# A change to a kernel

A Trainium2 kernel in raw Bass for eight cores. Each change is traced through the code before it is run; then its result is given, and at the end why.

## The inputs

From the reference program:

~~~python
D_MODEL = 1024
BATCH = 8
SEQ = 4096
DEPTH = 1
N_HEADS = 8
HEAD_DIM = 64
D_ATTN = N_HEADS * HEAD_DIM
BLOCK = 256
TOPK = 3
Q_CHUNK = 32
NUM_BUCKETS = 32
MAX_DISTANCE = 128
D_RNN = D_MODEL
RNN_BLOCKS = 16
RNN_BLOCK_DIM = D_RNN // RNN_BLOCKS
CONV_WIDTH = 4
LRU_C = 8.0
D_FF = 4 * D_MODEL
EPS = 1e-6
IN_SPLITS = (D_ATTN, D_ATTN, D_ATTN, D_RNN, D_RNN, D_MODEL, D_MODEL)
D_IN = sum(IN_SPLITS)
kernel_name = "hybrid_moba_rglru_gated_block"
def setup_inputs(seed: int = 0) -> dict:
    key = jax.random.key(seed)
    ks = jax.random.split(key, 20)
    L, D = DEPTH, D_MODEL
    nrm = lambda k, shape, s: jax.random.normal(k, shape, jnp.float32) * s
    u = jax.random.uniform(ks[13], (L, D_RNN), jnp.float32, minval=0.9, maxval=0.999)
    sa = u ** (1.0 / LRU_C)
    lam = jnp.log(sa) - jnp.log1p(-sa)
    return {
        "x": nrm(ks[0], (BATCH, SEQ, D), 1.0),
        "norm1_w": 1.0 + nrm(ks[1], (L, D), 0.02),
        "w_in": nrm(ks[2], (L, D, D_IN), D ** -0.5),
        "b_gate": nrm(ks[3], (L, 2, D), 0.1),
        "q_norm_w": 1.0 + nrm(ks[4], (L, HEAD_DIM), 0.02),
        "k_norm_w": 1.0 + nrm(ks[5], (L, HEAD_DIM), 0.02),
        "rel_bias": nrm(ks[6], (NUM_BUCKETS, N_HEADS), 0.2),
        "conv_w": nrm(ks[7], (L, CONV_WIDTH, D_RNN), CONV_WIDTH ** -0.5),
        "conv_b": nrm(ks[8], (L, D_RNN), 0.02),
        "w_rg_a": nrm(ks[9], (L, RNN_BLOCKS, RNN_BLOCK_DIM, RNN_BLOCK_DIM), RNN_BLOCK_DIM ** -0.5),
        "b_rg_a": nrm(ks[10], (L, D_RNN), 0.1),
        "w_rg_i": nrm(ks[11], (L, RNN_BLOCKS, RNN_BLOCK_DIM, RNN_BLOCK_DIM), RNN_BLOCK_DIM ** -0.5),
        "b_rg_i": nrm(ks[12], (L, D_RNN), 0.1),
        "lru_lambda": lam,
        "w_proj_attn": nrm(ks[14], (L, D_ATTN, D), D_ATTN ** -0.5),
        "w_proj_rnn": nrm(ks[15], (L, D_RNN, D), D_RNN ** -0.5),
        "w_out": nrm(ks[16], (L, D, D), D ** -0.5),
        "norm2_w": 1.0 + nrm(ks[17], (L, D), 0.02),
        "w_ff1": nrm(ks[18], (L, D, D_FF), D ** -0.5),
        "w_ff2": nrm(ks[19], (L, D_FF, D), D_FF ** -0.5),
    }
~~~

## The kernel

This version passes the check below. Parts that the changes do not touch are left out, as marked.

~~~python
import math
import contextlib
import numpy as np
import ml_dtypes
import concourse.bass as bass
import concourse.mybir as mybir
from concourse.bass_utils import run_bass_kernel_spmd
F32 = mybir.dt.float32
BF16 = mybir.dt.bfloat16
AF = mybir.ActivationFunctionType
ALU = mybir.AluOpType
AX = mybir.AxisListType
S, D, NH, DH = 4096, 1024, 8, 64
NT, CH, NCH, TPC = 32, 512, 8, 4
# ... lines 15 to 39 left out
    for nb in range(16):
# ... lines 41 to 68 left out
        kind, s, i = u
# ... lines 70 to 86 left out
        if fs and kind in "XG":
# ... lines 88 to 93 left out
def c_plan():
# ... lines 95 to 99 left out
    def load(what, *key):
        dense.append(("ld", (what,) + key))
# ... lines 102 to 114 left out
    for c in range(NCH):
        for half in range(2):
# ... lines 117 to 138 left out
            for dt in range(8):
# ... lines 140 to 145 left out
                if half == 1:
                    load("st", c, dt)
                    if nx and 1 <= dt < 5:
                        load("x1", c + 1, dt + 3)
    att = []
    pend = []
    for c in range(1, NCH):
        units = [(c, h, kt) for h in range(NH) for kt in range(4 * c + 4)]
        for i, (c_, h, kt) in enumerate(units):
            step = [("S", c, h, kt)]
            pend.append((c, h, kt))
            if len(pend) > 2:
                p = pend.pop(0)
                step.append(("AV",) + p)
                if p[2] == 4 * p[0] + 3:
                    step.append(("ON",) + p[:2])
# ... lines 162 to 168 stand in the diff
                if j % 2 == 0 and j // 2 < 4:
                    if j // 2 > 0:
                        att.append([("MT", c + 1, j // 2 - 1)])
                    att.append([("GM", c + 1, j // 2)])
                if j == 8:
                    att.append([("MT", c + 1, 3)])
    for p in list(pend):
        step = [("AV",) + p]
        if p[2] == 4 * p[0] + 3:
            step.append(("ON",) + p[:2])
        att.append(step)
# ... lines 180 to 183 left out
    done = 0
    j = 0
    later = []
    LATE = {"W1": 5, "O": 5, "GA": 4, "R": 6}
    for kind, key in dense:
# ... lines 189 to 193 left out
        for i in range(n):
# ... lines 195 to 200 left out
            while later and later[0][0] <= done:
                if i > i0:
                    out.append(("mm", kind, key, i0, i))
                    i0 = i
                out.append(later.pop(0)[1])
            done += 1
        out.append(("mm", kind, key, i0, n))
        out.append(("end", kind, key))
        if kind in LATE:
            later.append((done + LATE[kind], ("post", kind, key)))
            later.sort(key=lambda a: a[0])
        if kind == "O":
# ... lines 213 to 219 stand in the diff
    return out
def build_nc(counts=None):
    if counts is None:
# ... lines 223 to 225 left out
def program(counts):
    nc = bass.Bass("TRN2", target_bir_lowering=False)
    def dt_in(name, shape, dt=F32):
        return nc.dram_tensor(name, list(shape), dt, kind="ExternalInput").ap()
    def scr(name, shape, dt):
        return nc.dram_tensor(name, list(shape), dt, kind="Internal").ap()
# ... lines 232 to 236 left out
    wpa_d = dt_in("wpa_p", [128, 4 * D])
# ... lines 238 to 262 left out
    def at(name, off, shape, dt):
        h = nc.alloc_sbuf_tensor_at("s_" + name, [128] + list(shape), dt, offset=BASE + off)
        return h[(slice(None),) * (len(shape) + 1)]
    def ring_at(name, n, off, shape, dt, step):
        return [at("%s%d" % (name, i), off + i * step, shape, dt) for i in range(n)]
    identb = at("identb", 0, [128], BF16)
    pvec = at("pvec", 256, [8, 11], F32)
    nwc = at("nwc", 640, [8], F32)
# ... lines 271 to 274 left out
    qkw = at("qkw", 1024, [1], F32)
    kmBD = at("kmBD", 1088, [4, 2, 16], BF16)
# ... lines 277 to 280 left out
    BT = at("BT", 4928, [NH, 256], BF16)
    stg = ring_at("stg", 4, 9024, [4, 512], F32, 8192)
    qc0 = at("qc0", 54528, [NH, CH], BF16)
    kc0 = at("kc0", 62720, [4, CH], BF16)
    vc0 = at("vc0", 66816, [NH, VW], BF16)
    PTa = ring_at("PTa", 4, 71424, [CH], BF16, 1024)
    otma = at("otma", 75520, [4, 512], BF16)
    hk2 = at("hk2", 79616, [NH, 256], BF16)
    rcpa = at("rcpa", 83712, [4], F32)
    tabx = at("tabx", 83776, [NH], F32)
# ... lines 291 to 296 stand in the diff
    hb = ring_at("hb", 2, 140544, [D], BF16, 2048)
    junk = at("junk", 144640, [D], BF16)
    stat = at("stat", 146688, [4], F32)
    mhalf = at("mhalf", 146752, [16], F32)
    rstd = at("rstd", 146816, [4], F32)
    ssq = [[at("ssq%d%d" % (j, i), 146880 + 64 * (2 * j + i), [8], F32) for i in range(2)] for j in range(2)]
    kms = at("kms", 147136, [4], F32)
    hT = ring_at("hT", 4, 148736, [8, 128], BF16, 2048) + [at("hT4", 206080, [8, 128], BF16)]
    NHT = 5
    wqkv = ring_at("wqkv", 3, 156928, [8, 512], BF16, 8192)
    sq = ring_at("sq", 2, 181504, [512], F32, 2048)
    qa = ring_at("qa", 2, 185600, [512], BF16, 1024)
    ktm = ring_at("ktm", 2, 187648, [512], BF16, 1024)
    kst = ring_at("kst", 2, 197888, [4, 256], BF16, 2048)
    qst = ring_at("qst", 2, 201984, [4, 256], BF16, 2048)
    vst = at("vst", 208128, [NH, VW], BF16)
    wx = ring_at("wx", 4, 9024, [8, 256], BF16, 4096)
    wy = ring_at("wy", 4, 25408, [8, 256], BF16, 4096)
    wbd = ring_at("wbd", 2, 41792, [8, 128], BF16, 2048)
    xr = ring_at("xr", 4, 45952, [CH + 3], F32, 2112)
    cv = ring_at("cv", 4, 54528, [CH], F32, 2048)
    cvb = ring_at("cvb", 4, 62720, [CH], BF16, 1024)
    rr = ring_at("rr", 4, 66816, [CH], F32, 2048)
    ii = ring_at("ii", 4, 75008, [CH], F32, 2048)
    aa = ring_at("aa", 4, 83200, [CH], F32, 2048)
# ... lines 322 to 328 stand in the diff
    NT1 = 4
    t1 = ring_at("t1_", NT1, 189696, [CH], F32, 2048)
    t2 = ring_at("t2_", NT1, 197888, [CH], F32, 2048)
    t1x = ring_at("t1x", 2, 206080, [CH], F32, 2048)
    mst = ring_at("mst", 2, 210176, [CH], BF16, 1024)
# ... lines 334 to 336 left out
    sqt = ring_at("sqt", 2, 41792, [CH], F32, 2048)
    NX1 = 12
    x1T = ring_at("x1T", 4, 45952, [CH], F32, 2048) + ring_at("x1T_", 4, 140544, [CH], F32, 2048) + ring_at("x1T__", 4, 132352, [CH], F32, 2048)
    h2T = at("h2T", 54528, [8, CH], BF16)
    rs2 = at("rs2", 62720, [CH], F32)
    rl = [at("rl0", 64768, [CH], F32), at("rl1", 80640, [CH], F32)]
    qT = [at("qT0", 83200, [NH, CH], BF16), at("qT1", 115968, [NH, CH], BF16)]
# ... lines 344 to 346 left out
    mskT = at("mskT", 79616, [CH], BF16)
# ... lines 348 to 350 left out
    ss = at("ss", 128768, [CH], F32)
    gm = at("gm", 130816, [NH, 16], F32)
    m01 = at("m01", 131328, [NH, 16], F32)
    top8 = at("top8", 131840, [NH, 8], F32)
    maskb = at("maskb", 132096, [128], BF16)
    uT = at("uT", 148736, [16, CH], BF16)
    wsl = [at("wsl%d" % i, o, [4096], BF16) for i, o in enumerate((189696, 165120, 173312, 181504))]
    tr = ring_at("t1r", 2, 197888, [CH], F32, 2048)
    rmr = ring_at("rmr", 2, 201984, [CH], F32, 2048)
    PT = ring_at("PT", 6, 206080, [CH], BF16, 1024)
    banks = [nc.alloc_psum_tensor("bank%d" % i, [128, 512], F32) for i in range(8)]
    bankf = [b[:, :] for b in banks]
    bankb = [b[:, :].bitcast(BF16) for b in banks]
    sems = {}
    now = {}
# ... lines 366 to 373 stand in the diff
    for i in range(4):
        SHARED["wsl_in%d" % i] = "x_in%d" % i
        SHARED["t1_st%d" % i] = "stg_in%d" % i
# ... lines 377 to 384 left out
    def up(name, *key, by=1):
        n = SHARED.get(name, name)
        now[n] = now.get(n, 0) + by
        counts[(name,) + key] = now[n]
        return sem(name), by
    def ev(name, *key):
        return sem(name), last.get((name,) + key, 1)
# ... lines 392 to 399 left out
    def sync_program(e):
        def load_x(t):
            if t >= 4:
                e.wait_ge(*ev("hb", t - 4))
            e.dma_start(out=xs[t % 4], in_=x_d[t]).then_inc(*up("x_in%d" % (t % 4), t, by=16))
# ... lines 405 to 422 left out
        def store_q(t):
            if t >= TPC:
                e.wait_ge(*ev("qcp", t))
                e.dma_start(out=q_s[t // TPC, (t // 2) % 2], in_=qst[(t // 2) % 2]).then_inc(*up("q_st%d" % ((t // 2) % 2), t // 2, by=16))
        def store_k(t):
            e.wait_ge(*ev("kev", t))
            k_ = kst[(t // 2) % 2] if t >= TPC else kc0[:, :, (t - 1) * 128:(t + 1) * 128]
            e.dma_start(out=k_s[t // 2], in_=k_).then_inc(*up("k_st%d" % ((t // 2) % 2), t // 2, by=16))
        def store_v(c):
            e.wait_ge(*ev("vcp", 4 * c + 3))
            e.dma_start(out=v_s[:, c], in_=vc0 if c == 0 else vst).then_inc(*up("v_st", c, by=16))
        def load_h(c):
            for t in range(4 * c, 4 * c + 4):
# ... lines 436 to 454 stand in the diff
                store_q(t - 1)
                store_k(t - 1)
            if t % TPC == 0 and t > TPC:
                store_v(t // TPC - 1)
# ... lines 459 to 462 left out
            if t == 6:
                e.dma_start(out=pvec, in_=pvec_d.rearrange("p (t j) -> p t j", t=8, j=11)).then_inc(*up("vec_in", by=16))
                e.dma_start(out=nwc, in_=nwc_d).then_inc(*up("vec_in", by=16))
                e.dma_start(out=mtab, in_=cm_d.rearrange("p (a b c) -> p a b c", a=2, b=16, c=16)).then_inc(*up("vec_in", by=16))
            if t == 8:
                e.wait_ge(*ev("wrow"))
                e.dma_start(out=scr_w, in_=wrow[0:8, :]).then_inc(*up("scr_st", by=16))
                e.wait_ge(*ev("scr_st"))
                e.dma_start(out=hk2, in_=bass.AP(scr_w.tensor, 0, [[1, 128], [384, NH], [1, 256]])).then_inc(*up("hk_in", by=16))
# ... lines 472 to 480 left out
        for kind, s, i in BU:
# ... lines 482 to 625 left out
    def tensor_program(e):
# ... lines 627 to 636 left out
        def h_tr(t):
# ... lines 638 to 645 left out
        def qkv(t, j):
            b = 1 + na[0] % 4
            na[0] += 1
            where[t, j] = b
            if j == 0 or t < 4:
                e.wait_ge(*ev("hcp", t))
            if t == 0:
                e.wait_ge(*ev("cast_v", j))
                e.wait_ge(*ev("cast_s", j))
            take(b)
            for dt in range(8):
                m = e.matmul(out=bankf[b], lhsT=hT[t % NHT][:, dt, :], rhs=wqkv[j][:, dt, :], start=(dt == 0), stop=(dt == 7))
            m.then_inc(*up(("q_mm", "k_mm", "v_mm")[j], t))
            free[b] = (("mulq", "mulk", "vcp")[j], t)
        def qk_tr(t, j):
            e.wait_ge(*ev(("mulq", "mulk")[j], t))
            take(7)
            src = (qa, ktm)[j][t % 2]
            for hp in range(4):
                m = e.transpose(out=bankb[7][:, hp * 128:(hp + 1) * 128], in_=src[:, hp * 128:(hp + 1) * 128], identity=identb)
            m.then_inc(*up(("q_tr", "k_tr")[j], t))
            free[7] = (("qcp", "kev")[j], t)
# ... lines 668 to 699 left out
        def fin0(qt):
            e.wait_ge(*ev("on0", NH - 1))
# ... lines 702 to 707 left out
        nb = [0]
# ... lines 709 to 712 left out
        def X(s, ct):
# ... lines 714 to 726 left out
        def G(s, m_):
# ... lines 728 to 734 left out
            m.then_inc(*up("ga_mm", s, m_))
            where["g", s, m_] = b
            free[b] = ("g_s", s, m_)
            if s == 0:
                b = bank()
# ... lines 740 to 749 stand in the diff
        def A(s, g):
            for ct in range(4 * g, 4 * g + 4):
                e.wait_ge(*ev("cvb_p", s, ct))
# ... lines 753 to 798 left out
        def att0(n):
            for _ in range(n):
                i = ns[0]
                ns[0] += 1
                if i < 32:
                    s0(*units[i])
                if 1 <= i <= 32:
                    av0(*units[i - 1])
                if 34 <= i < 38:
                    fin0(i - 34)
        for t in range(TPC, NT):
            qkv(t, 0)
            if t > TPC:
                qk_tr(t - 1, 0)
            if t + 1 < NT:
                h_tr(t + 1)
            if t >= 10:
                att0(1)
# ... lines 817 to 826 stand in the diff
            if t == 9:
                for g in range(4):
# ... lines 829 to 845 stand in the diff
                R(s, i)
        nd = [0]
        nsb = [0]
# ... lines 849 to 851 left out
        for p in PLAN:
            what = p[0]
            if what == "S":
# ... lines 855 to 861 left out
                if kt == 0 and h == 0:
# ... lines 863 to 865 left out
                    else:
                        e.wait_ge(*ev("qz"))
# ... lines 868 to 870 left out
                e.matmul(out=bankf[b][:, 0:CH - q0], lhsT=kTr[gi % 2][0:80, o:o + 128], rhs=qT[c % 2][0:80, h, q0:CH], start=True, stop=True).then_inc(*up("s_mm", c, h, kt))
# ... lines 872 to 932 left out
            kind, key, i0, i1 = p[1:]
            for i in range(i0, i1):
# ... lines 935 to 985 left out
                if kind == "W2":
# ... lines 987 to 990 left out
                    if dt == 0:
                        e.wait_ge(*ev("u_p" if i % 3 == 2 else "u_v", c, half, i))
# ... lines 993 to 1000 left out
    def scalar_program(e, where):
        e.wait_ge(*ev("onesf"))
        e.activation(out=tmp8, in_=onesf[:, 0:8], func=AF.Square)
        def x_square(t):
            e.wait_ge(*ev("x_in%d" % (t % 4), t))
            if t > 0:
                e.wait_ge(*ev("xsq", t - 1))
            e.activation(out=junk, in_=xs[t % 4], func=AF.Square, scale=D ** -0.5, accum_out=stat[:, t % 4:t % 4 + 1]).then_inc(*up("xsq", t))
        def h_copy(t):
            e.wait_ge(*ev("h_tr", t))
# ... lines 1011 to 1014 left out
        def qk_square(t, j):
            e.wait_ge(*ev(("q_mm", "k_mm")[j], t))
            if t > 0:
                e.wait_ge(*ev(("redq", "redk")[j], t - 1))
# ... lines 1019 to 1023 left out
        def v_copy(t):
            c, tl = t // TPC, t % TPC
            e.wait_ge(*ev("v_mm", t))
            if t == 0:
                e.wait_ge(*ev("vones"))
            if c >= 2 and tl == 0:
                e.wait_ge(*ev("v_st", c - 1))
            v_ = vc0 if c == 0 else vst
            e.copy(out=v_[:, :, 0:260].rearrange("p h (t e) -> p h t e", t=4)[:, :, tl, 0:64],
                   in_=bankf[where[t, 2]].rearrange("p (a b) -> p a b", a=8, b=64)).then_inc(*up("vcp", t))
        def k_copy(t):
            e.wait_ge(*ev("k_tr", t))
            if t == 0:
                e.wait_ge(*ev("qkw"))
            g, o = (t // 2) % 2, (t % 2) * 128
            if t < TPC:
                dst = kc0[:, :, t * 128:(t + 1) * 128]
            else:
# ... lines 1042 to 1048 stand in the diff
            i = na[0]
            na[0] += 1
            if i >= 32:
                return
            h, kt = i // 4, i % 4
            nq = CH - kt * 128
            e.wait_ge(*ev("bias0", h, kt))
            if i >= 4:
                e.wait_ge(*ev("av0_mm", (i - 4) // 4, kt))
            e.activation(out=PTa[i % 4][:, 0:nq], in_=bankf[6][:, 0:nq], func=AF.Exp).then_inc(*up("ex0", h, kt))
# ... lines 1059 to 1097 left out
        x_square(4)
        qk_square(0, 1)
        qk_square(1, 1)
        h_copy(4)
        qk_square(2, 1)
# ... lines 1103 to 1114 stand in the diff
            if t >= 10:
                exp0()
# ... lines 1117 to 1126 stand in the diff
                e.activation(out=tmp8, in_=pvec[:, :, 7], func=AF.Exp, scale=-1.0).then_inc(*up("sp1"))
                e.wait_ge(*ev("sp1"))
                e.activation(out=tmp8, in_=tmp8, func=AF.Ln, bias=1.0).then_inc(*up("sp2"))
            if t >= 28:
                if t == 28:
                    e.wait_ge(*ev("s0_mm", NH - 1, 3))
# ... lines 1133 to 1138 stand in the diff
            if kind == "Y":
                gelu(s, i)
            if kind == "G":
                e.wait_ge(*ev("ga_mm", s, i))
# ... lines 1143 to 1150 stand in the diff
                    e.wait_ge(*ev("ta_mm", s, ct))
                    if (s, i) != (0, 0):
                        e.wait_ge(*ev("orn_p", *((s, ct - 4) if i else (s - 1, ct + 4))))
# ... lines 1154 to 1171 left out
        for p in PLAN:
# ... lines 1173 to 1185 left out
            if p[0] == "end" and p[1] == "W1":
# ... lines 1187 to 1189 left out
                if n >= 2:
                    f2 = (n - 2) % 16
                    e.wait_ge(*ev("u_p" if f2 % 3 == 2 else "u_v", (n - 2) // 32, (n - 2) // 16 % 2, f2))
                e.activation(out=rl[n % 2], in_=bankf[where["W1", p[2]]], func=AF.Relu).then_inc(*up("relu", c, half, f))
            if p[0] == "post" and p[1] == "O":
# ... lines 1195 to 1206 left out
                e.activation(out=dst, in_=x1T[(c * 8 + dt) % NX1], func=AF.Square, scale=D ** -0.5).then_inc(*up("sqx", c, dt))
            if p[0] == "RS":
                c = p[1]
                e.wait_ge(*ev("nr_mm", c))
                if c > 0:
                    e.wait_ge(*ev("h2T", c - 1, 7))
                e.activation(out=rs2, in_=bankf[where["nr", c]], func=AF.Ln, bias=EPS).then_inc(*up("ln", c))
                e.wait_ge(*ev("ln", c))
                e.activation(out=rs2, in_=rs2, func=AF.Exp, scale=-0.5).then_inc(*up("rs2", c))
    def vector_program(e, where):
        e.memset(ap=onesf, constant=1.0).then_inc(*up("onesf"))
        e.memset(ap=mhalf, constant=-0.5).then_inc(*up("mhalf"))
        e.memset(ap=kmBD.rearrange("p a b c -> p (a b c)"), constant=0.0).then_inc(*up("km0"))
        e.memset(ap=hstate, constant=0.0).then_inc(*up("hst"))
        for h2 in range(2):
            e.memset(ap=qc0.rearrange("p (a e) n -> p a e n", e=2)[(1 - h2) * 64:(2 - h2) * 64, :, h2, :], constant=0.0).then_inc(*up("qc0z"))
        e.memset(ap=tabx[32:33, :], constant=NEG).then_inc(*up("tabx"))
        def h_norm(t):
            e.wait_ge(*ev("rstd", t))
            if t == 0:
                e.wait_ge(*ev("nw_v", 1))
            if t >= 2:
                e.wait_ge(*ev("h_tr", t - 2))
            e.scalar_tensor_tensor(out=hb[t % 2], in0=xs[t % 4], scalar=rstd[:, t % 4:t % 4 + 1], in1=nw, op0=ALU.mult, op1=ALU.mult).then_inc(*up("hb", t))
# ... lines 1231 to 1234 left out
        def red(t, j):
            e.wait_ge(*ev(("sqq", "sqk")[j], t))
            if t >= 2:
                e.wait_ge(*ev(("mulq", "mulk")[j], t - 2))
            e.tensor_reduce(out=ssq[j][t % 2], in_=sq[j].rearrange("p (a b) -> p a b", a=8, b=64), axis=AX.X, op=ALU.add).then_inc(*up(("redq", "redk")[j], t))
        def mul(t, j):
            e.wait_ge(*ev(("rsq", "rsk")[j], t))
            if t >= 2:
                e.wait_ge(*ev(("q_tr", "k_tr")[j], t - 2))
            e.tensor_tensor(out=(qa, ktm)[j][t % 2].rearrange("p (a b) -> p a b", a=8, b=64), in0=bankf[where[t, j]].rearrange("p (a b) -> p a b", a=8, b=64),
                            in1=ssq[j][t % 2].unsqueeze(2).to_broadcast([128, 8, 64]), op=ALU.mult).then_inc(*up(("mulq", "mulk")[j], t))
        def q_copy(t):
            e.wait_ge(*ev("q_tr", t))
            src = bankb[7][:, 0:512].rearrange("p (a b) -> p a b", a=4, b=128)
            if t < TPC:
                if t == 0:
                    e.wait_ge(*ev("qc0z"))
                for h2 in range(2):
                    e.tensor_copy(out=qc0.rearrange("p (a e) n -> p a e n", e=2)[h2 * 64:(h2 + 1) * 64, :, h2, t * 128:(t + 1) * 128],
                                  in_=src[h2 * 64:(h2 + 1) * 64]).then_inc(*up("qcp", t))
                return
            g, o = (t // 2) % 2, (t % 2) * 128
# ... lines 1257 to 1269 stand in the diff
                e.tensor_scalar(out=kmBD[h2 * 64:(h2 + 1) * 64, :, h2, nb], in0=kms[h2 * 64:(h2 + 1) * 64, :], scalar1=1.0 / 256, scalar2=None, op0=ALU.mult).then_inc(*up("km", nb))
        na = [0]
        def att0():
            i = na[0]
            na[0] += 1
            if i < 32:
                h, kt = i // 4, i % 4
                nb_ = min(256, CH - kt * 128)
                e.wait_ge(*ev("s0_mm", h, kt))
                if i == 0:
                    e.wait_ge(*ev("BT", 3))
                e.tensor_tensor(out=bankf[6][:, 0:nb_], in0=bankf[6][:, 0:nb_], in1=BT[:, h, 0:nb_], op=ALU.add).then_inc(*up("bias0", h, kt))
            if 1 <= i <= 32 and i % 4 == 0:
                h = i // 4 - 1
                o4 = bankf[5][:, 0:260].rearrange("p (a b) -> p a b", a=4, b=65)
                e.wait_ge(*ev("av0_mm", h, 3))
                if h > 0:
                    e.wait_ge(*ev("on0", h - 1))
                e.reciprocal(out=rcpa, in_=o4[:, :, 64]).then_inc(*up("rcp0", h))
                e.wait_ge(*ev("rcp0", h))
                e.tensor_tensor(out=otma[:, :, h * 64:(h + 1) * 64], in0=o4[:, :, 0:64], in1=rcpa.unsqueeze(2).to_broadcast([128, 4, 64]), op=ALU.mult).then_inc(*up("on0", h))
            if 34 <= i < 38:
                qt = i - 34
                e.wait_ge(*ev("fin0_tr", qt))
                e.tensor_copy(out=oT0[:, :, qt * 128:(qt + 1) * 128], in_=bankb[5 + qt % 2][:, 0:512].rearrange("p (a b) -> p a b", a=4, b=128)).then_inc(*up("oT0", qt))
        def conv(s, ct):
# ... lines 1296 to 1298 left out
            for j in range(3):
                e.scalar_tensor_tensor(out=cv[r], in0=xr[r][:, j:j + CH], scalar=pvec[:, ct, j:j + 1], in1=cv[r], op0=ALU.mult, op1=ALU.add).then_inc(*(up("conv%d" % j, s, ct) if j < 2 else up("conv_v", s, ct)))
                if j < 2:
                    e.wait_ge(*ev("conv%d" % j, s, ct))
        def gate_mul(s, m):
            e.wait_ge(*ev("r_s", s, m))
            e.wait_ge(*ev("r_mm", s, m))
            e.scalar_tensor_tensor(out=t2[m % NT1], in0=t2[m % NT1], scalar=1.0, in1=bankf[where["o", s, m]], op0=ALU.add, op1=ALU.mult).then_inc(*up("r_v", s, m))
# ... lines 1307 to 1327 left out
        mul(3, 0)
        e.wait_ge(*ev("qk_in"))
        e.scalar_tensor_tensor(out=qkw, in0=qkcol[:, 0:1], scalar=DH ** -0.5, in1=qkcol[:, 1:2], op0=ALU.mult, op1=ALU.mult).then_inc(*up("qkw"))
# ... lines 1331 to 1333 left out
        mul(1, 1)
        q_copy(2)
        red(3, 1)
        q_copy(3)
        mul(2, 1)
        mul(3, 1)
# ... lines 1340 to 1363 stand in the diff
            if t == 9:
                for g in range(4):
                    e.wait_ge(*ev("BT_mm", g))
                    e.tensor_copy(out=BT[:, 2 * g:2 * g + 2, :], in_=bankf[5 + g % 2].rearrange("p (a b) -> p a b", a=2, b=256)).then_inc(*up("BT", g))
            if t == 10:
                e.wait_ge(*ev("vec_in"))
                for jj, src in enumerate((5, 6, 8, 9)):
                    e.tensor_scalar(out=hbias[:, :, jj], in0=pvec[:, :, src], scalar1=0.5, scalar2=None, op0=ALU.mult).then_inc(*up("hbias"))
                e.wait_ge(*ev("sp2"))
# ... lines 1373 to 1383 stand in the diff
                e.scalar_tensor_tensor(out=t1[i % NT1], in0=t1[i % NT1], scalar=1.0, in1=bankf[where["p", 0, i]], op0=ALU.add, op1=ALU.mult).then_inc(*up("pa0_v", i))
            if kind == "A":
                for ct in range(4 * i, 4 * i + 4):
# ... lines 1387 to 1389 left out
                    e.scalar_tensor_tensor(out=ii[r], in0=ii[r], scalar=1.0, in1=cv[r], op0=ALU.add, op1=ALU.mult).then_inc(*up("mid", s, ct))
# ... lines 1391 to 1394 left out
            if kind == "F":
# ... lines 1396 to 1398 left out
                e.tensor_tensor(out=rr[r], in0=ii[r], in1=rr[r], op=ALU.mult).then_inc(*up("drive", s, i))
                e.wait_ge(*ev("drive", s, i))
                if s > 0:
                    e.wait_ge(*ev("hst", s - 1, i))
                e.tensor_tensor_scan(out=ii[r], data0=aa[r], data1=rr[r], initial=hstate[:, i:i + 1], op0=ALU.mult, op1=ALU.add).then_inc(*up("scan", s, i))
                e.wait_ge(*ev("scan", s, i))
# ... lines 1405 to 1412 stand in the diff
                c, h, kt = p[1:]
                q0 = max(0, kt - 4 * c) * 128
                if kt >= 4 * c - 1:
# ... lines 1416 to 1418 left out
                    e.tensor_tensor(out=sl, in0=sl, in1=BT[:, h, b0:b0 + nb_], op=ALU.add).then_inc(*up("bias", c, h, kt))
            if what == "ON":
# ... lines 1421 to 1424 left out
                elif c == 1:
                    e.wait_ge(*ev("orn_p", NCH - 1, 7))
                else:
                    e.wait_ge(*ev("on", c - 1, NH - 1))
# ... lines 1429 to 1432 left out
                e.tensor_tensor(out=otm[:, :, h * 64:(h + 1) * 64], in0=o4[:, :, 0:64], in1=rcp.unsqueeze(2).to_broadcast([128, 4, 64]), op=ALU.mult).then_inc(*up("on", c, h))
            if what == "GM":
# ... lines 1435 to 1437 left out
                if tl > 0:
                    e.wait_ge(*ev("maskb", c, tl - 1))
                elif c > 2:
                    e.wait_ge(*ev("maskb", c - 1, 3))
                e.tensor_tensor(out=gm, in0=bankf[where["gm", c, tl]][:, 0:128].rearrange("p (a b) -> p a b", a=8, b=16),
                                in1=mtab[:, 0, b, :].unsqueeze(1).to_broadcast([128, 8, 16]), op=ALU.add).then_inc(*up("gm_v", c, tl))
                e.wait_ge(*ev("gm_v", c, tl))
                for h in range(NH):
                    e.max(out=top8[:, h, :], in_=gm[:, h, :]).then_inc(*up("top8", c, tl))
                e.wait_ge(*ev("top8", c, tl))
                e.tensor_tensor(out=m01, in0=gm, in1=top8[:, :, 2:3].to_broadcast([128, 8, 16]), op=ALU.is_lt).then_inc(*up("m01", c, tl))
                e.wait_ge(*ev("m01", c, tl))
# ... lines 1450 to 1453 left out
                e.tensor_tensor(out=maskb.rearrange("p (a b) -> p a b", a=8), in0=m01, in1=mtab[:, 1, b, :].unsqueeze(1).to_broadcast([128, 8, 16]), op=ALU.mult).then_inc(*up("maskb", c, tl))
            if what == "MT":
# ... lines 1456 to 1459 left out
                e.tensor_copy(out=mskT[:, tl * 128:(tl + 1) * 128], in_=bankb[where["mt", c, tl]][:, 0:128]).then_inc(*up("mskT", c, tl))
            if what == "FN":
                c, qt = p[1:]
                e.wait_ge(*ev("fin_tr", c, qt))
# ... lines 1464 to 1476 stand in the diff
                e.wait_ge(*ev("tr_in%d" % (m % 2), c, m))
                e.scalar_tensor_tensor(out=tr[m % 2], in0=tr[m % 2], scalar=1.0, in1=bankf[where["GA", p[2]]], op0=ALU.add, op1=ALU.mult).then_inc(*up("pa_v", c, m))
            if what == "post" and p[1] == "GA" and p[2][1] % 2 == 1:
                c, m = p[2]
                e.wait_ge(*ev("pa_v", c, m))
                e.wait_ge(*ev("op_mm", c - 1, 7))
                e.tensor_tensor(out=mT[:, m, :], in0=tr[m % 2], in1=rmr[m % 2], op=ALU.add).then_inc(*up("mT_v", c, m))
            if what == "end" and p[1] == "O":
# ... lines 1485 to 1487 left out
                e.wait_ge(*ev("x1_%d" % (n % NX1), "in", n))
                e.scalar_tensor_tensor(out=x1T[n % NX1], in0=bankf[where["O", p[2]]], scalar=0.5, in1=x1T[n % NX1], op0=ALU.mult, op1=ALU.add).then_inc(*up("op_v", c, dt))
            if what == "sum" and p[2][1] == 7:
                c, dt = p[2]
                e.wait_ge(*ev("sqx", c, dt))
                e.wait_ge(*ev("ss_p", c, 6))
                e.tensor_tensor(out=ss, in0=ss, in1=sqt[dt % 2], op=ALU.add).then_inc(*up("ss", c, 7))
            if what == "post" and p[1] == "W1" and p[2][2] % 3 != 2:
# ... lines 1496 to 1500 left out
                e.tensor_tensor(out=uT[:, f, :], in0=rl[n % 2], in1=rl[n % 2], op=ALU.mult).then_inc(*up("u_v", c, half, f))
            if what == "end" and p[1] == "W2":
# ... lines 1503 to 1505 left out
                e.wait_ge(*(ev("op_v", c, dt) if half == 0 else ev("x1_v", c, 0, dt)))
                e.tensor_tensor(out=x1T[n % NX1], in0=bankf[where["W2", p[2]]], in1=x1T[n % NX1], op=ALU.add).then_inc(*up("x1_v", c, half, dt))
            if what == "post" and p[1] == "R":
                gate_mul(*p[2])
    def gpsimd_program(e, where):
        for v_ in (vc0, vst):
            e.memset(ap=v_.rearrange("p a b -> p (a b)"), constant=1.0).then_inc(*up("vones"))
        e.memset(ap=hist.rearrange("p a b -> p (a b)"), constant=0.0).then_inc(*up("hist0"))
        def x_rstd(t):
            s_ = stat[:, t % 4:t % 4 + 1]
            e.wait_ge(*ev("xsq", t))
            if t >= 4:
                e.wait_ge(*ev("hb", t - 4))
            e.tensor_scalar(out=s_, in0=s_, scalar1=EPS, scalar2=None, op0=ALU.add).then_inc(*up("xeps", t))
            e.wait_ge(*ev("xeps", t))
            if t == 0:
                e.wait_ge(*ev("mhalf"))
            e.tensor_tensor(out=rstd[:, t % 4:t % 4 + 1], in0=s_, in1=mhalf[:, 0:1], op=ALU.pow).then_inc(*up("rstd", t))
        def qk_rstd(t, j):
            s_ = ssq[j][t % 2]
            e.wait_ge(*ev(("redq", "redk")[j], t))
# ... lines 1527 to 1532 stand in the diff
            if s == 0 and ct == 0:
                e.wait_ge(*ev("hist0"))
# ... lines 1535 to 1539 left out
        def tail(s, ct):
# ... lines 1541 to 1548 left out
        for t in range(4):
            x_rstd(t)
        for t in range(4):
            qk_rstd(t, 0)
        x_rstd(4)
        qk_rstd(0, 1)
        qk_rstd(1, 1)
# ... lines 1556 to 1561 stand in the diff
            if p == 1:
                loads.append(("bd", 0))
        loads += [("ga", 0), ("ga", 1)]
        def load(what, p):
            if what == "x":
                e.dma_start(out=wx[p], in_=k8(wr_d[0, p])).then_inc(*up("wxy_in%d" % p, by=16))
            if what == "y":
                e.dma_start(out=wy[p], in_=k8(wr_d[1, p])).then_inc(*up("wxy_in%d" % p, by=16))
            if what == "bd":
                for j in range(2):
                    e.dma_start(out=wbd[j], in_=k8(wbd_d[j])).then_inc(*up("wbd_in", by=16))
# ... lines 1573 to 1589 stand in the diff
                    e.wait_ge(*ev("cast_s", j))
            if t % 2 == 0 and loads:
                load(*loads.pop(0))
            if t >= 28:
                if t == 28:
                    head(0, 0)
                tail(0, t - 28)
                head(0, t - 27)
                if t == 28:
                    for b in range(2):
                        e.wait_ge(*ev("k_st%d" % b, b))
# ... lines 1601 to 1615 stand in the diff
            i = nw_[0]
            nw_[0] += 1
            if i >= 4:
                e.wait_ge(*ev("wc%d" % (i % 4), i - 4))
            e.dma_start(out=wff_s[i], in_=wff_d[i]).then_inc(*up("wc%d" % (i % 4), i, by=16))
        for kind, s, i in BU:
            if kind == "X":
                tail(s, i)
                if (s, i) != (NCH - 1, 7):
                    head(*nx[8 * s + i + 1])
                conv_cast(s, i)
            if kind == "G" and s == 0:
                if i == 0:
                    e.wait_ge(*ev("mulk", NT - 1))
                    e.wait_ge(*ev("k_tr", NT - 1))
# ... lines 1631 to 1638 stand in the diff
                    e.tensor_tensor(out=rr[ct % 4], in0=aa[ct % 4], in1=aa[ct % 4], op=ALU.mult).then_inc(*up("rr_p", s, ct))
                if s == 1 and i == 0:
                    e.dma_start(out=wpo_s[:, 0:4, :], in_=wpa_d.rearrange("p (a b) -> p a b", a=4)).then_inc(*up("wpo0", by=16))
# ... lines 1642 to 1646 left out
            if kind == "F":
# ... lines 1648 to 1652 left out
                elif s == 1:
                    e.wait_ge(*ev("pa0_mm", 7))
                e.tensor_tensor(out=orn[o], in0=ii[i % 4], in1=gq[i % 4], op=ALU.mult).then_inc(*up("orn_p", s, i))
            if kind == "R" and s == 0:
# ... lines 1657 to 1660 left out
                e.tensor_tensor(out=mst[i % 2], in0=t2[i % NT1], in1=t1x[i % 2], op=ALU.add).then_inc(*up("mst_p", i))
        for p in PLAN:
            if p[0] == "post" and p[1] == "W1" and p[2][2] % 3 == 2:
# ... lines 1664 to 1668 left out
                e.tensor_tensor(out=uT[:, f, :], in0=rl[n % 2], in1=rl[n % 2], op=ALU.mult).then_inc(*up("u_p", c, half, f))
            if p[0] == "post" and p[1] == "GA" and p[2][1] % 2 == 0:
                c, m = p[2]
                e.wait_ge(*ev("pa_v", c, m))
                e.wait_ge(*ev("op_mm", c - 1, 7))
                e.tensor_tensor(out=mT[:, m, :], in0=tr[m % 2], in1=rmr[m % 2], op=ALU.add).then_inc(*up("mT_p", c, m))
            if p[0] == "sum" and 1 <= p[2][1] < 7:
                c, dt = p[2]
                e.wait_ge(*ev("sqx", c, dt))
                e.wait_ge(*(ev("ss_p", c, dt - 1) if dt > 1 else ev("sqx", c, 0)))
                e.tensor_tensor(out=ss, in0=ss, in1=sqt[dt % 2], op=ALU.add).then_inc(*up("ss_p", c, dt))
# ... lines 1680 to 1750 left out
~~~

## The check

Each version is built for the chip and then run in the instruction-level simulator with its race detector on. The run must end, and the outputs must be finite and agree with the reference within bounds. A version can fail by a data race, a semaphore race, a deadlock, NaN or inf, wrong values, a read of memory that it has not written, or a refusal by the build. The simulator fills memory that was never written with NaN and refuses most reads of bytes that still belong to an earlier tile.

## Change 1, to the kernel above

~~~diff
--- before.py
+++ after.py
@@ -162,7 +162,7 @@
             att.append(step)
             if c > 1 and i in (4, 6, 8, 10):
                 att.append([("FN", c - 1, (i - 4) // 2)])
-            if c + 1 < NCH and i == (NH - 2) * (4 * c + 4):
+            if c + 1 < NCH and i == 3 * (4 * c + 4):
                 att.append([("QL", c + 1)])
             if c + 1 < NCH and i >= (NH - 2) * (4 * c + 4) + 4:
                 j = i - (NH - 2) * (4 * c + 4) - 4
@@ -213,7 +213,8 @@
             later.append((done + 9, ("sum", kind, key)))
             if key[1] == 7:
                 later.append((done + 15, ("NR", key[0])))
-                later.append((done + 18, ("RS", key[0])))
+                later.append((done + 22, ("RS", key[0])))
+                later += [(done + 26 + 2 * d2, ("HN", key[0], d2)) for d2 in range(8)]
             later.sort(key=lambda a: a[0])
     out += [a[1] for a in later]
     assert j == len(att)
@@ -291,6 +292,7 @@
     Gs = at("Gs", 83840, [384], F32)
     wrow = at("wrow", 85376, [384], BF16)
     Js = at("Js", 86144, [128], BF16)
+    kscr = at("kscr", 87040, [4, 128], F32)
     oT0 = at("oTa", 132352, [4, CH], BF16)
     xs = ring_at("xs", 2, 124160, [D], F32, 4096) + [at("xs2", 189696, [D], F32), at("xs3", 193792, [D], F32)]
     nw = at("nw", 136448, [D], F32)
@@ -322,7 +324,7 @@
     gq = ring_at("gq", 4, 91392, [CH], F32, 2048)
     hTb = ring_at("hTb", 2, 99584, [TPC, 8, 128], BF16, 8192) + [at("hTb2", 140544, [TPC, 8, 128], BF16)]
     wga = ring_at("wga", 4, 115968, [8, 256], BF16, 4096)
-    wps = ring_at("wps", 2, 136448, [4, 256], BF16, 2048)
+    wps = ring_at("wps", 2, 136448, [4, 256], BF16, 2048) + ring_at("wps_", 2, 140544, [4, 256], BF16, 2048)
     orn = ring_at("orn", 8, 148736, [CH], BF16, 1024) + ring_at("orn_", 8, 132352, [CH], BF16, 1024)
     wgr = ring_at("wgr", 4, 156928, [8, 256], BF16, 8192)
     wpr = ring_at("wpr", 4, 161024, [8, 256], BF16, 8192)
@@ -366,8 +368,8 @@
     last = dict(counts)
     SHARED = {"s_mm": "q_mm", "av_mm": "k_mm", "w2_mm": "v_mm", "op_mm": "q_tr", "fin_tr": "k_tr", "w1_mm": "h_tr", "nr_mm": "nwb_mm", "gm_mm": "s0_mm", "mk_tr": "av0_mm",
               "pa_mm": "fin0_tr", "ex": "hcp", "relu": "vcp", "ln": "kev", "rs2": "xsq", "sqx": "sqq", "on": "on0", "rcp": "rcp0", "oT": "oT0", "bias": "bias0", "op_v": "hb",
-              "pa_v": "redq", "x1_v": "mulq", "h2T": "mulk", "u_v": "redk", "mT_v": "qcp", "u_p": "rstd", "mT_p": "rsq", "ss_p": "rsk", "gm_v": "kred", "maskb": "km",
-              "mskT": "BT", "m01": "wrow", "top8": "qc0z", "ss": "qkw", "epsk": "epsq", "xeps": "epsq", "conv1": "conv0", "scan": "drive",
+              "pa_v": "redq", "x1_v": "mulq", "h2T": "mulk", "u_v": "redk", "mT_v": "qcp", "u_p": "rstd", "mT_p": "rsq", "ss_p": "rsk", "epsk": "epsq", "xeps": "epsq", "kred": "epsq",
+              "gm_v": "khalf", "maskb": "redk", "mskT": "BT", "m01": "wrow", "top8": "qc0z", "ss": "qkw", "conv1": "conv0", "scan": "drive",
               "mhalf": "onesf", "km0": "onesf", "tabx": "onesf", "sp2": "sp1", "hist0": "vones", "k_tr": "q_tr", "fin_tr": "q_tr"}
     for i in range(5):
         SHARED["x1_%d" % i] = "h_st%d" % i
@@ -436,19 +438,23 @@
                 e.wait_ge(*ev("h_st%d" % (t % NHT), t))
             if c >= 3:
                 e.wait_ge(*ev("r_mm", c - 3, 7))
+            if c == 2:
+                e.wait_ge(*ev("pa0_mm", 7))
             e.dma_start(out=hTb[c % 3], in_=h_s.rearrange("t p a b -> p t a b")[:, c * TPC:(c + 1) * TPC]).then_inc(*up("hb_in%d" % (c % 3), c, by=16))
         load_x(4)
         store_h(0)
         load_x(5)
         load_w(2)
+        load_x(6)
+        load_x(7)
         for t in range(1, 5):
             store_h(t)
         store_k(1)
         store_k(3)
         store_v(0)
         for t in range(TPC, NT):
-            if t + 2 < NT:
-                load_x(t + 2)
+            if t + 4 < NT:
+                load_x(t + 4)
             if t + 1 < NT:
                 store_h(t + 1)
             if t % 2 == 0 and t > TPC:
@@ -740,10 +746,10 @@
                 if m_ == 0:
                     e.wait_ge(*ev("oT0", 3))
                 if m_ % 2 == 0:
-                    e.wait_ge(*ev("wps_in%d" % (p % 2), p))
+                    e.wait_ge(*ev("wps_in%d" % (p // 2)))
                 take(b)
                 for kt in range(4):
-                    m = e.matmul(out=bankf[b], lhsT=wps[p % 2][:, kt, o:o + 128], rhs=oT0[:, kt, :], start=(kt == 0), stop=(kt == 3))
+                    m = e.matmul(out=bankf[b], lhsT=wps[p][:, kt, o:o + 128], rhs=oT0[:, kt, :], start=(kt == 0), stop=(kt == 3))
                 m.then_inc(*up("pa0_mm", m_))
                 where["p", 0, m_] = b
                 free[b] = ("pa0_v", m_)
@@ -817,10 +823,8 @@
             qkv(t, 1)
             if t > TPC:
                 qk_tr(t - 1, 1)
+            qkv(t, 2)
             if t >= 10:
-                att0(1)
-            qkv(t, 2)
-            if t >= 24 or t == 23:
                 att0(1)
             if t == 7:
                 bias1()
@@ -829,17 +833,14 @@
                     bias2(g)
             if t >= 28:
                 X(0, t - 28)
+        qk_tr(NT - 1, 0)
+        qk_tr(NT - 1, 1)
         assert ns[0] >= 38
-        qk_tr(NT - 1, 0)
-        tail = [True]
         for kind, s, i in BU:
             if kind == "X":
                 X(s, i)
             if kind == "G":
                 G(s, i)
-                if tail[0]:
-                    tail[0] = False
-                    qk_tr(NT - 1, 1)
             if kind == "A":
                 A(s, i)
             if kind == "R":
@@ -1042,7 +1043,7 @@
                 dst = kst[g][:, :, o:o + 128]
                 if t % 2 == 0 and t >= 2 * TPC:
                     e.wait_ge(*ev("k_st%d" % g, t // 2 - 2))
-                    e.wait_ge(*ev("kred", t // 2 - 2))
+                    e.wait_ge(*ev("khalf", t // 2 - 2))
             e.activation(out=dst, in_=bankb[7][:, 0:512].rearrange("p (a b) -> p a b", a=4, b=128), func=AF.Identity, scale=qkw).then_inc(*up("kev", t))
         na = [0]
         def exp0():
@@ -1103,12 +1104,13 @@
         x_square(5)
         qk_square(3, 1)
         w_cast(2)
+        x_square(6)
         for t in range(4):
             v_copy(t)
             k_copy(t)
         for t in range(TPC, NT):
-            if t + 2 < NT:
-                x_square(t + 2)
+            if t + 3 < NT:
+                x_square(t + 3)
             qk_square(t, 0)
             if t + 1 < NT:
                 h_copy(t + 1)
@@ -1117,10 +1119,8 @@
             qk_square(t, 1)
             if t > TPC:
                 k_copy(t - 1)
+            v_copy(t)
             if t >= 10:
-                exp0()
-            v_copy(t)
-            if t >= 23:
                 exp0()
             if t == 8:
                 e.wait_ge(*ev("vec_in"))
@@ -1133,6 +1133,7 @@
                     e.wait_ge(*ev("hbias"))
                 x_evac(0, t - 28)
                 gelu(0, t - 28)
+        k_copy(NT - 1)
         for kind, s, i in BU:
             if kind == "X":
                 x_evac(s, i)
@@ -1143,8 +1144,6 @@
                 if (s, i) >= (0, 4):
                     e.wait_ge(*ev("t1_st%d" % (i % NT1), *((s, i - 4) if i >= 4 else (s - 1, i + 4))))
                 e.activation(out=t1[i % NT1], in_=bankf[where["g", s, i]], func=AF.Tanh, scale=0.5, bias=hbias[:, i, 2:3]).then_inc(*up("g_s", s, i))
-                if (s, i) == (0, 0):
-                    k_copy(NT - 1)
             if kind == "A":
                 for ct in range(4 * i, 4 * i + 4):
                     r = ct % 4
@@ -1257,13 +1256,14 @@
             if t % 2 == 0 and t >= 2 * TPC:
                 e.wait_ge(*ev("q_st%d" % g, t // 2 - 2))
             e.tensor_copy(out=qst[g][:, :, o:o + 128], in_=src).then_inc(*up("qcp", t))
-        def k_mean(nb):
+        def k_halves(nb):
             e.wait_ge(*ev("kev", 2 * nb + 1))
             if nb > 0:
-                e.wait_ge(*ev("km", nb - 1))
+                e.wait_ge(*ev("kred", nb - 1, 1))
             k_ = kc0[:, :, nb * 256:(nb + 1) * 256] if nb < 2 else kst[nb % 2]
-            e.tensor_reduce(out=kms, in_=k_, axis=AX.X, op=ALU.add).then_inc(*up("kred", nb))
-            e.wait_ge(*ev("kred", nb))
+            e.tensor_tensor(out=kscr, in0=k_[:, :, 0:128], in1=k_[:, :, 128:256], op=ALU.add).then_inc(*up("khalf", nb))
+        def k_mean(nb):
+            e.wait_ge(*ev("kred", nb, 1))
             if nb == 0:
                 e.wait_ge(*ev("km0"))
             for h2 in range(2):
@@ -1340,24 +1340,24 @@
         h_norm(5)
         for t in range(TPC, NT):
             if t > TPC:
+                mul(t - 1, 1)
                 q_copy(t - 1)
-                mul(t - 1, 1)
             red(t, 0)
+            if t >= 10:
+                att0()
             if t + 2 < NT:
                 h_norm(t + 2)
-            if t == TPC:
-                k_mean(0)
-                k_mean(1)
-            if t >= 10:
-                att0()
             red(t, 1)
             mul(t, 0)
             if t >= 10:
                 att0()
-            if t % 2 == 0 and t > TPC:
+            if t == TPC:
+                k_halves(0)
+                k_mean(0)
+            if t % 2 == 0:
+                k_halves(t // 2 - 1)
+            else:
                 k_mean(t // 2 - 1)
-            if t >= 23:
-                att0()
             if t == 7:
                 e.wait_ge(*ev("wrow_mm"))
                 e.tensor_copy(out=wrow[0:8, :], in_=bankf[7][0:8, 0:384]).then_inc(*up("wrow"))
@@ -1373,11 +1373,14 @@
                 e.tensor_scalar(out=nsp, in0=tmp8, scalar1=-4.0, scalar2=None, op0=ALU.mult).then_inc(*up("hbias"))
             if t >= 28:
                 conv(0, t - 28)
+        mul(NT - 1, 1)
         q_copy(NT - 1)
-        mul(NT - 1, 1)
         for kind, s, i in BU:
             if kind == "X":
                 conv(s, i)
+            if (kind, s, i) == ("X", NCH - 1, 4):
+                e.wait_ge(*ev("ga_mm", NCH - 1, 3))
+                e.memset(ap=qT[1][64:80, :, :].rearrange("p a b -> p (a b)").bitcast(F32), constant=0.0).then_inc(*up("qz"))
             if kind == "G" and s == 0:
                 e.wait_ge(*ev("g_s", s, i))
                 e.wait_ge(*ev("pa0_mm", i))
@@ -1405,8 +1408,6 @@
                 e.tensor_copy(out=hstate[:, i:i + 1], in_=ii[r][:, CH - 1:CH]).then_inc(*up("hst", s, i))
             if kind == "R":
                 gate_mul(s, i)
-        e.wait_ge(*ev("ga_mm", NCH - 1, 7))
-        e.memset(ap=qT[1][64:80, :, :].rearrange("p a b -> p (a b)").bitcast(F32), constant=0.0).then_inc(*up("qz"))
         for p in PLAN:
             what = p[0]
             if what == "S":
@@ -1464,13 +1465,12 @@
                 if c > 2 and qt == 0:
                     e.wait_ge(*ev("pa_mm", c - 2, 7))
                 e.tensor_copy(out=oT[c % 2][:, :, qt * 128:(qt + 1) * 128], in_=bankb[where["fin", c, qt]][:, 0:512].rearrange("p (a b) -> p a b", a=4, b=128)).then_inc(*up("oT", c, qt))
-            if what == "RS":
-                c = p[1]
+            if what == "HN":
+                c, d2 = p[1:]
                 e.wait_ge(*ev("rs2", c))
                 if c > 0:
                     e.wait_ge(*ev("w1_mm", c - 1, 1, 15))
-                for d2 in range(8):
-                    e.scalar_tensor_tensor(out=h2T[:, d2, :], in0=x1T[(c * 8 + d2) % NX1], scalar=nwc[:, d2:d2 + 1], in1=rs2, op0=ALU.mult, op1=ALU.mult).then_inc(*up("h2T", c, d2))
+                e.scalar_tensor_tensor(out=h2T[:, d2, :], in0=x1T[(c * 8 + d2) % NX1], scalar=nwc[:, d2:d2 + 1], in1=rs2, op0=ALU.mult, op1=ALU.mult).then_inc(*up("h2T", c, d2))
             if what == "end" and p[1] == "GA":
                 c, m = p[2]
                 e.wait_ge(*ev("pa_mm", c, m))
@@ -1527,6 +1527,15 @@
             e.tensor_scalar(out=s_, in0=s_, scalar1=EPS, scalar2=None, op0=ALU.add).then_inc(*up(("epsq", "epsk")[j], t))
             e.wait_ge(*ev(("epsq", "epsk")[j], t))
             e.tensor_tensor(out=s_, in0=s_, in1=mhalf[:, 0:8], op=ALU.pow).then_inc(*up(("rsq", "rsk")[j], t))
+        def k_mean(nb):
+            e.wait_ge(*ev("khalf", nb))
+            n = 64
+            while n:
+                out = kscr[:, :, 0:n] if n > 1 else kms.unsqueeze(2)
+                e.tensor_tensor(out=out, in0=kscr[:, :, 0:n], in1=kscr[:, :, n:2 * n], op=ALU.add).then_inc(*up("kred", nb, n))
+                if n > 1:
+                    e.wait_ge(*ev("kred", nb, n))
+                n //= 2
         def k8(ap):
             return ap.rearrange("p (a b) -> p a b", a=8)
         def head(s, ct):
@@ -1556,6 +1565,7 @@
         qk_rstd(2, 1)
         x_rstd(5)
         qk_rstd(3, 1)
+        x_rstd(6)
         loads = []
         for p in range(4):
             loads += [("x", p), ("y", p)]
@@ -1573,17 +1583,19 @@
             if what == "ga":
                 e.dma_start(out=wga[p], in_=k8(wr_d[2, p])).then_inc(*up("wga_in%d" % p, by=16))
             if what == "ps":
-                if p >= 2:
-                    e.wait_ge(*ev("pa0_mm", 2 * p - 3))
-                e.dma_start(out=wps[p % 2], in_=wpa_d.rearrange("p (k n) -> p k n", k=4)[:, :, p * 256:(p + 1) * 256]).then_inc(*up("wps_in%d" % (p % 2), p, by=16))
+                e.dma_start(out=wps[p], in_=wpa_d.rearrange("p (k n) -> p k n", k=4)[:, :, p * 256:(p + 1) * 256]).then_inc(*up("wps_in%d" % (p // 2), by=16))
             if what == "gr":
                 e.dma_start(out=wgr[p], in_=k8(wr_d[3, p])).then_inc(*up("wgr_in%d" % p, by=16))
                 e.dma_start(out=wpr[p], in_=k8(wpr_d[p])).then_inc(*up("wgr_in%d" % p, by=16))
         for t in range(TPC, NT):
-            if t + 2 < NT:
-                x_rstd(t + 2)
             qk_rstd(t, 0)
+            if t + 3 < NT:
+                x_rstd(t + 3)
             qk_rstd(t, 1)
+            if t == TPC:
+                k_mean(0)
+            if t % 2 == 0:
+                k_mean(t // 2 - 1)
             if t == TPC:
                 for j in range(3):
                     e.wait_ge(*ev("cast_v", j))
@@ -1601,15 +1613,19 @@
                     e.wait_ge(*ev("km", 1))
                     e.wait_ge(*ev("s0_mm", NH - 1, 3))
                 conv_cast(0, t - 28)
-            if t == 30:
+            if t == 28:
                 e.wait_ge(*ev("hb", 29))
-                e.wait_ge(*ev("xsq", 29))
                 load("ga", 2)
                 load("ga", 3)
+            if t == 30:
+                e.wait_ge(*ev("hb", NT - 1))
+                load("ps", 0)
+                load("ps", 1)
+            if t == 31:
+                e.wait_ge(*ev("h_tr", NT - 1))
+                load("ps", 2)
+                load("ps", 3)
         assert not loads
-        e.wait_ge(*ev("hb", NT - 1))
-        load("ps", 0)
-        load("ps", 1)
         nx = [(s, ct) for s in range(NCH) for ct in range(8)]
         nw_ = [0]
         def w_store():
@@ -1631,8 +1647,6 @@
                     e.wait_ge(*ev("v_mm", NT - 1))
                     for p in range(4):
                         load("gr", p)
-                if i in (1, 3):
-                    load("ps", (i + 3) // 2)
             if kind == "E":
                 for ct in range(4 * i, 4 * i + 4):
                     e.wait_ge(*ev("cap", s, ct))
~~~

### Trace

1. Hunks in order.
- Plan: `QL` moves from `(NH - 2) * (4 * c + 4)` to `3 * (4 * c + 4)`; `RS` goes to `done + 22`, with eight `HN` items at `done + 26 + 2 * d2`.
- Memory: `kscr` at 87040; `wps` grows to four slots, two of them at 140544.
- `SHARED`: `kred` to `epsq`, `gm_v` to `khalf`, `maskb` to `redk`.
- Sync: `load_h(2)` waits `pa0_mm 7`; x loads run four tiles ahead.
- Tensor: `wps[p]`; two `att0` calls per trip; both last `qk_tr` directly after the loop.
- Scalar: `khalf` wait, `x_square(t + 3)`, two `exp0`, earlier last `k_copy`.
- Vector: `k_halves`/`k_mean`, `mul` before `q_copy`, earlier `qz`, split `h2T`.
- GpSimd: tree sum in `k_mean`, `x_rstd(t + 3)`, earlier `ga` and `ps` loads.

2. `kscr` bytes: 4*128*4 = 2048, so 87040..89088. `Js` ends at 86400, so there is no overlap there. Later owners are `aa[1]` (85248..87296), `aa[2]` (87296..89344) and `qT[0]`. Can `aa` be written before GpSimd's `k_mean(14)` at t=30 ends? Vector's `k_mean(14)` at t=31 waits `kred(14,1)`, and `conv(0,3)` stands after it. The A matmuls wait `cvb_p` up to ct=3, whose cast follows on GpSimd. The gate results that `aa` derives from come after that, so the reuse is ordered.

3. The mean itself. `k_halves(nb)` adds columns 0:128 and 128:256. GpSimd runs n=64,32,...,2 in `kscr`, each followed by a wait on `kred(nb,n)`, then n=1 into `kms.unsqueeze(2)`, shape [128,4,1]. Input halves 0:n and n:2n are disjoint, and all 256 columns are counted. All operands are SBUF, legal for GpSimd.
- First trip: t=4 does `k_halves(0)`, `k_mean(0)`, `k_halves(1)`; t=5 does `k_mean(1)`.
- Middle: t=16 halves 7, t=17 mean 7.
- Last: t=30 halves 14, t=31 mean 14. Block 15 was not averaged before either: the old trips ended at `k_mean(14)`.

Overwrite of `kscr`: `k_halves` waits `kred(nb-1,1)`. Overwrite of `kms`: GpSimd's mean nb waits `khalf(nb)`, issued after vector's `km(nb-1)` reads; VectorE is strict FIFO in the Trainium skill's PSUM page. Reuse of `kst`: `k_copy` waits `khalf(t//2-2)`, the last reader now.

4. Does that handshake lock? At t=4 vector stops in `k_mean(0)` for GpSimd, which must first finish `qk_rstd(4,1)`. That needs `redk(4)`, and `red(4,1)` stands earlier on vector. `k_halves(1)` needs `kev(3)`, from the scalar prologue. At even t, `kev(t-1)` needs `k_tr(t-1)`, which needs `mulk(t-1)` and `qcp(t-1)`, both at the head of vector's trip. There is no cycle.

5. Semaphores. `epsq`, `epsk`, `xeps` and `kred` are all incremented by GpSimd; `gm_v` and `khalf` by vector; `maskb`, `u_v` and `redk` by vector. Each shared count therefore has one writing engine. `wps_in0` and `wps_in1` take two DMAs each, and `ev` without key returns the last count, the full total; no partial threshold is used.

6. x prefetch. `load_x(6)` and `load_x(7)` wait `hb(2)` and `hb(3)`. `hb(3)` needs `h_tr(1)` and `rstd(3)`, neither of which needs a later sync item in the printed lines. `stat` column 2 is rewritten by `x_square(6)`: its `x_in` follows `hb(2)`, which follows `rstd(2)`. In the loop `load_x(t+4)` waits `hb(t)`, produced in vector trip t-2. The last is tile 31 at t=27, and `x_square(31)` comes at t=28.

7. Weight reuse. `wga[2]`, `wga[3]` (124160, 128256) are `xs[0]`, `xs[1]`; tiles 28 and 29 are the last users, and `hb(29)` also implies `xsq(29)` through `rstd`. `wps[0..1]` cover `nw`, released by `hb(31)`. `wps[2..3]` are 140544..144640, exactly the two `hb` slots, released by `h_tr(31)`. `hTb2` covers them next and now waits `pa0_mm 7`, the last matmul on `wps[3]`. Could that wait lock sync? `t1_st` stores feed G(0,4) onward; the call position of `load_h(2)` is left out. That remains open and no fault is shown.

8. Attention of chunk 0: two calls for 22 trips give 44, above 38. i=36 and 37 now fall at t=28. Tensor call i waits for `ex0(i-1)`, scalar for `bias0(i)`, vector for `s0_mm(i)`; in trip t vector's first call follows `red(t,0)` and its second follows `mul(t,0)`, so each engine meets its producer. Does X(0,0) at t=28 collide with the `oT0` copies in banks 5 and 6? It depends on `fin0`'s bank bookkeeping, left out; elsewhere `take`/`free` guard each bank. `otma` lies under `ii`, written after A matmuls that follow `fin0` on tensor.

9. `qz`: `qT[1]` is 115968..124160, equal to `wga[0]` and `wga[1]`, used by G with m 0..3. The wait is `ga_mm(7,3)`, the last read. Should G(7,3) follow X(7,4) in `BU`, tensor would still have to reach it without vector; X and G free their banks through scalar. The unit order is left out, so this closes only in part.

10. `HN`. Each item waits `rs2(c)` and `w1_mm(c-1,1,15)`, writes one `h2T` row and increments under the same key. `rs2` reuse waits `h2T(c-1,7)`. The later W2 update of `x1T` waits `w2_mm`, which stands behind W1 matmuls that waited `h2T(c,7)`. The danger: a W1 matmul waiting `h2T(c,d2)` placed before `HN(c,d2)` with an attention S between would lock, as vector's bias waits `s_mm`. The number of dense matmuls between O(c,7) and W1(c,0,0) is left out. The old plan already needed at least `done + 18`; the new last item is at `done + 40`.

11. `QL` earlier: `qT[(c+1)%2]` was last read by S of chunk c-1, all issued before chunk c starts. The wait on the load itself is left out. The moved `qk_tr(31,1)` takes bank 7 after `qcp(31)`, which vector issues after its loop; `k_copy(31)` follows at the same place on scalar. GpSimd's waits on `mulk(31)` and `k_tr(31)` still hold before the `gr` loads.

12. Weighing: no printed line yields a race, a wrong value or a semaphore mix. What is left is three possible deadlocks on unseen order (`HN`, `load_h(2)`, `qz`), `HN` first. The riskiest new access is `wps[2..3]` over `hb` and under `hTb2`, closed by `e.wait_ge(*ev("h_tr", NT - 1))` and `e.wait_ge(*ev("pa0_mm", 7))`. The forecast is a pass, with deadlock as the main alternative.

Verdict before the run: it passes the check (chance of passing: 66 in 100).

### Result

The version passed the check.

## Why change 1 passed

A near version failed with a data race:

~~~text
RaceCondition: Serialization hazard (Pool instruction with Q7 core 0 reading SBUF partitions 64-79 then Pool instruction with Q7 core 4 reading SBUF partitions 64-79): the earlier instruction is Pool instruction #61 and engine Pool is only synchronized with Pool instructions through #59 when the current instruction issues; two Q7 cores both reading, or both writing, the same 16 SBUF partitions at the same time can corrupt data and hang the Pool engine (seen on trn2 hardware). Make the Pool engine wait for the earlier instruction's completion before it issues the current one.
Earlier instruction:
[cut]
~~~

From that version to this one:

~~~diff
--- before.py
+++ after.py
@@ -1260,7 +1260,13 @@
             e.wait_ge(*ev("kev", 2 * nb + 1))
             if nb > 0:
-                e.wait_ge(*ev("km", nb - 1))
+                e.wait_ge(*ev("kred", nb - 1, 1))
             k_ = kc0[:, :, nb * 256:(nb + 1) * 256] if nb < 2 else kst[nb % 2]
             e.tensor_tensor(out=kscr, in0=k_[:, :, 0:128], in1=k_[:, :, 128:256], op=ALU.add).then_inc(*up("khalf", nb))
+        def k_mean(nb):
+            e.wait_ge(*ev("kred", nb, 1))
+            if nb == 0:
+                e.wait_ge(*ev("km0"))
+            for h2 in range(2):
+                e.tensor_scalar(out=kmBD[h2 * 64:(h2 + 1) * 64, :, h2, nb], in0=kms[h2 * 64:(h2 + 1) * 64, :], scalar1=1.0 / 256, scalar2=None, op0=ALU.mult).then_inc(*up("km", nb))
         na = [0]
         def att0():
@@ -1348,6 +1354,9 @@
             if t == TPC:
                 k_halves(0)
+                k_mean(0)
             if t % 2 == 0:
                 k_halves(t // 2 - 1)
+            else:
+                k_mean(t // 2 - 1)
             if t == 7:
                 e.wait_ge(*ev("wrow_mm"))
@@ -1525,10 +1534,7 @@
                 out = kscr[:, :, 0:n] if n > 1 else kms.unsqueeze(2)
                 e.tensor_tensor(out=out, in0=kscr[:, :, 0:n], in1=kscr[:, :, n:2 * n], op=ALU.add).then_inc(*up("kred", nb, n))
-                e.wait_ge(*ev("kred", nb, n))
+                if n > 1:
+                    e.wait_ge(*ev("kred", nb, n))
                 n //= 2
-            if nb == 0:
-                e.wait_ge(*ev("km0"))
-            for h2 in range(2):
-                e.tensor_scalar(out=kmBD[h2 * 64:(h2 + 1) * 64, :, h2, nb], in0=kms[h2 * 64:(h2 + 1) * 64, :], scalar1=1.0 / 256, scalar2=None, op0=ALU.mult).then_inc(*up("km", nb))
         def k8(ap):
             return ap.rearrange("p (a b) -> p a b", a=8)
~~~

The place most likely to break is the end of GpSimd's new `k_mean`. Its tree runs on whole 128-partition operands that all start at partition 0. The per-head scaling needs two half-partition operations on `kms[h2 * 64:(h2 + 1) * 64, :]`. In this version VectorE does them, after `e.wait_ge(*ev("kred", nb, 1))`.

The near version did them on GpSimd. For h2=1 the operand starts at partition 64, and Q7 cores count from the operand's start, so core 0 reads partitions 64-79. The next operation starting at 0 reads them with core 4. That is the message's pair of cores. After block 0 Pool's wait on `khalf(1)` covered `km(0)`, because `k_halves(1)` then waited for it. After each later block nothing made Pool wait for the `km` increment before its next compute instruction, which fits "only synchronized with Pool instructions through #59" against #61. The cut message does not name the pair, but of the printed Pool operands only those of the h2=1 `tensor_scalar` start at 64, so it is the earlier one; in printed order the next compute operation after the first such block, block 1, is that of `qk_rstd`, which starts at 0.

The deciding rule is in the message: two Q7 cores may not read the same 16 partitions unordered. The GPSIMD skill page adds that consecutive Pool instructions are no barrier between cores, but states only the stale-read case.

Here every printed GpSimd `k_mean` operand starts at 0, so dropping the wait for n=1 brings no second core. The kernel before the change was protected because its whole `k_mean` ran on VectorE. Hardware behaviour was not run.

The trace in hindsight. The forecast was right. Steps 3 and 4 decided it, with the `khalf`/`kred` handshake. Recounted: 2048 bytes for `kscr`, means ending at block 14, 22 trips giving 44 calls, `HN` ending at done + 40.

The gap is in step 3: "All operands are SBUF, legal for GpSimd" is true, but start partitions and Q7 cores were never compared. Steps 7, 8, 9, 10 and 11 leaned on left-out lines. The pass settles, for the simulator, the open deadlock doubts on `load_h(2)`, `qz` and `HN`.

To carry over. When work moves to GpSimd, compare the start partitions of neighbouring Pool operands: one starting at 64 beside one that starts at 0 and reaches past partition 63 puts different Q7 cores on the same partitions and needs a wait on the earlier one's completion.
